# A change to a kernel

A Trainium2 kernel in raw Bass. Each change is traced through the code before it is run; then its result is given, and at the end why.

## The inputs

From the reference program:

~~~python
D_MODEL = 1024
BATCH = 1
SEQ = 256
DEPTH = 1
N_META = 16
EPS = 1e-6
SB_HEADS = 8
SB_HEAD_DIM = D_MODEL // 16
SB_WIDTH = SB_HEADS * SB_HEAD_DIM
SB_BLOCK = 128
GLA_HEADS = 4
GLA_DV = D_MODEL // 8
GLA_DK = GLA_DV // 2
GLA_WIDTH = GLA_HEADS * GLA_DV
GLA_KW = GLA_HEADS * GLA_DK
GLA_GATE_RANK = 16
GLA_TAU = 16.0
GLA_CHUNK = 64
MIX_WIDTH = SB_WIDTH + GLA_WIDTH
IN_SPLITS = [SB_WIDTH, SB_WIDTH, SB_WIDTH, GLA_KW, GLA_KW, GLA_WIDTH, GLA_WIDTH, GLA_GATE_RANK]
IN_COLS = sum(IN_SPLITS)
PEER_HEADS = 8
PEER_NKEYS = 128
PEER_TOPK = 16
PEER_QDIM = 128
PEER_HALF = PEER_QDIM // 2
N_EXPERTS = PEER_NKEYS * PEER_NKEYS
PEER_BLOCK = 256
N_HEADS = 8
HEAD_DIM = 128
ATTN_WIDTH = N_HEADS * HEAD_DIM
N_IDX_HEADS = 8
IDX_DIM = 64
TOPK_MAX = 256
CONV_WIDTH = D_MODEL
CONV_K = 3
D_FF = ((8 * D_MODEL // 3 + 255) // 256) * 256
Q_BLOCK = 128
IDX_SCALE = (N_IDX_HEADS ** -0.5) * (IDX_DIM ** -0.5)
PROJ_WIDTH = int(sum(_PROJ_SIZES))
_drawn_inputs = setup_inputs
def setup_inputs(seed=0):
    out = dict(first_inputs(seed))
    for name, value in second_inputs(seed + 1).items():
        if name != "x":
            out[name + "_2"] = value
    return out
def setup_inputs(seed=0):
    import zlib
    import numpy as np
    out = dict(_drawn_inputs(seed))
    spreads = {}
    factors = {'norm_ffn_g_2': 4.068, 'norm_final_g_2': 2.824}
    for name, (base, spread) in spreads.items():
        noise = np.random.default_rng([zlib.crc32(name.encode()), seed]).standard_normal(out[name].shape)
        drawn = base * np.exp(spread * noise) if base else spread * noise
        out[name] = __import__('jax').numpy.asarray(drawn.astype(out[name].dtype))
    for name, factor in factors.items():
        out[name] = (out[name] * factor).astype(out[name].dtype)
    return out
~~~

## The kernel

This version passes the check below. Parts that the changes do not touch are left out, as marked.

~~~python
import math
from contextlib import ExitStack
import numpy as np
import concourse.bass as bass
from concourse import mybir
F32 = mybir.dt.float32
F32R = mybir.dt.float32r
BF16 = mybir.dt.bfloat16
U32 = mybir.dt.uint32
ALU = mybir.AluOpType
ACT = mybir.ActivationFunctionType
AX = mybir.AxisListType
# ... lines 13 to 16 left out
REAL = 256
T = META + REAL
# ... lines 19 to 38 left out
D_FF = ((8 * D // 3 + 255) // 256) * 256
FF = D_FF // P
# ... lines 41 to 44 left out
RING = 4
LEAD = 2
def stages():
    counts = [("w_in_features", 16), ("w_in_values", 8), ("w_out", 8), ("w_peer_q", 8),
              ("w_in_2_features", 44),
              ("w_in_2_values", 8), ("w_in_2_gates", 16), ("w_conv_out_2", 8), ("w_attn_out_2", 8), ("w_out_2", 8),
              ("w_gate_up_2", 2 * D_FF // COLS), ("w_down_2", D_FF // COLS)]
# ... lines 52 to 56 left out
FIRST, COUNT, BLOCKS = stages()
# ... lines 58 to 69 left out
for _name, _n in (("w_in_features", 16), ("w_in_values", 12), ("w_out", 8), ("w_peer_q", 8),
                  ("w_in_2_features", 44), ("w_in_2_values", 12),
                  ("w_in_2_gates", 16), ("w_conv_out_2", 8), ("w_attn_out_2", 8), ("w_out_2", 8), ("w_gate_up_2", 2 * FF)):
# ... lines 73 to 84 left out
PAIR = 2 * META
OWN_FROM = 6
OWN = (0, 5, 10, 15, 20, 26, 32)
def build(nc, stream, rows_dram, small_dram, keys_dram, kiwi_dram, gain_dram, x_dram, gain_rows_dram, meta_2_dram, out_dram):
    with ExitStack() as ctx:
# ... lines 90 to 95 left out
        ring = sb("ring", [P, RING, BLOCK])
# ... lines 97 to 99 left out
        x_hi = sb("x_hi", [P, C * T], F32R)
# ... lines 101 to 119 left out
        x_parts = {n: (tokens_of(x_hi, n), tokens_of(x_lo, n)) for n in (T, REAL)}
# ... lines 121 to 126 left out
        def carve(sizes, offsets=None):
            at, parts = 0, {}
            for name, n in sizes:
                parts[name] = work[:, at:at + n]
                if offsets is not None:
# ... lines 132 to 179 left out
        for name, n in (("qp", PH * REAL), ("sc", CHAINS * 2 * NKEYS), ("v", 2 * TOPK), ("cand", SPREAD),
                        ("tv", SLOTS), ("gate", SLOTS), ("sum", CHAINS), ("rsum", CHAINS), ("ix", 2 * TOPK),
                        ("pos", TOPK), ("hi", TOPK), ("lo", TOPK), ("af", TOPK), ("bf", TOPK), ("row1", TOPK),
# ... lines 183 to 210 left out
        ffa = carve([("ffa", FF * REAL), ("sg", 2 * REAL), ("up", 2 * REAL), ("out", 2 * D), ("gain", D), ("final_sq", 2 * D), ("final", 4)])
        hidden = ffa["ffa"].rearrange("p (n t) -> p n t", n=FF)
# ... lines 213 to 219 left out
        block_begun, w_hi_ready, w_lo_ready = sem("block_begun"), sem("w_hi_ready"), sem("w_lo_ready")
        x_hi_ready, x_lo_ready = sem("x_hi_ready"), sem("x_lo_ready")
# ... lines 222 to 275 left out
        X_CONV, X_ATTN = X_MIX + 1, X_MIX + 2
        HIDDEN0 = 2 * (X_ATTN + 1)
        AT_MIXED, AT_FFN = C, 2 * C
        def split_hi(act, b, turn=None):
            if b >= BLOCKS:
                return
            t, k = (0, b % RING) if turn is None else (turn, b % RING)
            act.wait_ge(landed[k], t * 16 + 16 * (b // RING + 1))
            if turn is not None or b >= RING:
                act.wait_ge(block_begun, t * RING + (b - RING + 2))
            nc.scalar.activation(w_hi[:, k, :], ring[:, k, :], ACT.Copy).then_inc(w_hi_ready, 1)
        def split_lo(dve, b, turn=None):
            if b >= BLOCKS:
                return
            t, k = (0, b % RING) if turn is None else (turn, b % RING)
            dve.wait_ge(w_hi_ready, t * RING + (b + 1))
            nc.vector.tensor_tensor(w_lo[:, k, :], ring[:, k, :], w_hi[:, k, :].bitcast(F32),
                                    ALU.subtract).then_inc(w_lo_ready, 1)
        def operand_hi(act, n, src, ready, value, each=1, halves=(0, 1), parts=None):
            parts = parts or x_parts[src.shape[2]]
            for half in halves:
                if ready is not None:
                    act.wait_ge(ready, value + each * half)
                c = slice(4 * half, 4 * half + 4)
                nc.scalar.activation(parts[0][:, c, :], src[:, c, :], ACT.Copy).then_inc(x_hi_ready, 1)
        def operand_lo(dve, n, src, halves=(0, 1), parts=None):
            parts = parts or x_parts[src.shape[2]]
            for half in halves:
                dve.wait_ge(x_hi_ready, 2 * n + half + 1)
                c = slice(4 * half, 4 * half + 4)
                nc.vector.tensor_tensor(parts[1][:, c, :], src[:, c, :], parts[0][:, c, :].bitcast(F32),
                                        ALU.subtract).then_inc(x_lo_ready, 1)
        def bank_is_free(eng, g, turn=None):
            if turn is not None:
                eng.wait_ge(tile_taken[BANK[g]], turn + ORD[g])
# ... lines 311 to 324 left out
        def _(sp):
# ... lines 326 to 334 left out
            with sp.Fori(1, BLOCKS // RING) as i:
# ... lines 336 to 408 left out
        def _(pe):
# ... lines 410 to 414 left out
            def parts_ready(b, turn=0):
                pe.wait_ge(w_lo_ready, turn * RING + (b + 1))
            def column_block(b, g, tokens, turn=0, tile_turn=None, owed=False, operand=None, skip=0, parts=None, low_first=False):
                parts_ready(b, turn)
# ... lines 419 to 421 left out
                if operand is not None:
# ... lines 423 to 425 left out
                for n, (c, part) in enumerate(products):
                    w = w_lo if part == "lh" else w_hi
                    x = xl if part == "hl" else xh
                    if operand is not None and c % 4 == 0 and part != "lh":
                        pe.wait_ge(x_hi_ready if part == "hh" else x_lo_ready, 2 * operand + c // 4 + 1)
# ... lines 431 to 436 left out
            def columns(name, tokens, operand, owed=False):
                b0, g0, n = FIRST[name], TILE0[name], COUNT[name]
                looped = n // RING if n > 4 * RING else 0
                if looped:
                    for k in range(RING):
                        column_block(b0 + k, g0 + k, tokens, operand=operand if k == 0 else None)
                    with pe.Fori(1, looped) as i:
# ... lines 444 to 447 left out
            def value_blocks(name, between=None):
# ... lines 449 to 452 left out
                for n in range(COUNT[name] // 2):
# ... lines 454 to 456 left out
                    for j in range(3):
# ... lines 458 to 460 left out
                        for c in range(C):
                            hi = w_hi[:, k:k + 2, c * P:(c + 1) * P]
                            lo = w_lo[:, k:k + 2, c * P:(c + 1) * P]
                            if j == 0:
                                i = mm(out[0:PAIR], x_meta[:, c, :, :], hi, start=c == 0, stop=False)
                                if c == 0:
                                    i.then_inc(block_begun, 1)
                                last = mm(out[0:PAIR], x_meta[:, c, :, :], lo, start=False, stop=c == C - 1)
# ... lines 469 to 471 left out
                            mm(out, xh[:, c, at:at + P], hi, start=c == 0, stop=False)
                            mm(out, xh[:, c, at:at + P], lo, start=False, stop=False)
                            last = mm(out, xl[:, c, at:at + P], hi, start=False, stop=c == C - 1)
                        last.then_inc(tile_ready, 1)
                        if between is not None:
# ... lines 477 to 520 left out
            def head_scores(h):
                rows = slice(64 * (h % 2), 64 * (h % 2) + 64)
                q, k = feat[rows, h // 2, :], feat[rows, 4 + h // 2, :]
# ... lines 524 to 623 left out
            def mix_pass(k, step):
# ... lines 625 to 628 left out
                for c in ((4, 5, 6, 7), (0, 1), (2, 3))[step]:
                    for w, x in ((w_hi, mh), (w_hi, ml), (w_lo, mh)):
                        last = mm(out, w[:, slot, c * P:(c + 1) * P], x[:, c, :], start=step == 0 and first is None,
                                  stop=step == 2 and c == 3 and w is w_lo)
                        first = last if first is None else first
# ... lines 634 to 653 left out
            def key_scores(h):
# ... lines 655 to 657 left out
                for half in range(2):
                    rows = slice(64 * half, 64 * half + 64)
                    for t in range(2):
                        at = REAL * (h % 2) + P * t
                        last = mm(ps[:, 4 + half, at:at + P], qp[rows, h, t * P:t * P + P],
                                  keys_w[rows, h, :], start=True, stop=True)
# ... lines 664 to 769 left out
            def row_tile(b, t, turn=0, n=0):
                parts_ready(b, turn)
                pe.wait_ge(x_lo_ready, turn * RING + (n + 1))
                k = b % RING
                hi, lo = (x_hi[:, at:at + P] for at in (2 * k * REAL + P * t, (2 * k + 1) * REAL + P * t))
                first = None
                for x, w in ((hi, w_hi), (hi, w_lo), (lo, w_hi)):
                    for j in range(2):
                        last = mm(ps[:, 4 + 2 * t + j, :], x, w[:, k, 512 * j:512 * j + 512],
                                  start=False, stop=True, skip_group_check=True)
                        first = last if first is None else first
# ... lines 781 to 801 left out
            for n in range(16):
# ... lines 803 to 811 left out
                rows = slice(64 * (h % 2), 64 * (h % 2) + 64)
                mm(ps[:, 4 + n % 2, 0:seen], feat2[rows, QI + h // 2, META + P * t:META + P * t + P],
                   two["kidup"][rows, 0:seen], start=True, stop=True).then_inc(idx_ready, 1)
            for n in range(3, 11, 2):
                with pe.Fori(n, n + 2) as i:
# ... lines 817 to 882 left out
            with pe.Fori(1, 2 * FF // RING) as i:
                for k in range(RING):
                    column_block(b0 + k, g0 + k, REAL, i, i, parts=peer_x)
            b0, turns = FIRST["w_down_2"], FF // RING
            with pe.Fori(0, turns) as i:
                for k in range(RING):
                    first, _ = row_tile(b0 + k, 0, i, HIDDEN0 + k)
                    first.then_inc(block_begun, 1)
                    row_tile(b0 + k, 1, i, HIDDEN0 + k)
            for t in range(2):
                for k in range(turns * RING, FF):
                    _, last = row_tile(b0 + k, t, 0, HIDDEN0 + k)
                last.then_inc(down_ready, 1)
        @block.scalar
        def _(act):
# ... lines 898 to 903 left out
            def square(src, sq, piece):
                c = slice(2 * piece, 2 * piece + 2)
                a(sq[:, c, :], src[:, c, :], ACT.Square).then_inc(squares_ready, 1)
# ... lines 907 to 913 left out
            def take(g, out, tokens, turn=0, rows=P):
                act.wait_ge(tile_ready, turn + g + 1)
                a(out, bank_of(g)[0:rows, 0:tokens], ACT.Copy).then_inc(tile_taken[BANK[g]], 1)
            def ahead(b, turn=None):
                split_hi(act, b + LEAD, turn)
            def value_tiles(name, out):
                for n in range(COUNT[name] // 2):
                    ahead(FIRST[name] + 2 * n)
                    ahead(FIRST[name] + 2 * n + 1)
                    for j in range(n % 2, 3, 2):
                        rows = P if j else PAIR
                        take(TILE0[name] + 3 * n + j, out[0:rows, j, 2 * COLS * n:2 * COLS * (n + 1)], 2 * COLS, rows=rows)
# ... lines 926 to 1000 left out
            def head_squares(part, src, ready, at):
                act.wait_ge(ready, at)
                a(part, src, ACT.Square).then_inc(head_sq, 1)
            def head_root(k, part, src, width):
                act.wait_ge(head_sum, k + 1)
                a(part, src, ACT.Ln, scale=1.0 / width, bias=eps[:, 0:1]).then_inc(head_logged, 1)
# ... lines 1007 to 1013 left out
            for s in range(16):
# ... lines 1015 to 1018 left out
                else:
# ... lines 1020 to 1023 left out
                    if n % 2 == 0:
                        cols = VALUE_AT[n // 3]
                        rows = P if n % 3 else PAIR
                        take(TILE0["w_in_values"] + n, vtok[0:rows, n % 3, cols:cols + 2 * COLS], 2 * COLS, rows=rows)
# ... lines 1028 to 1153 left out
            def part_hi(at, half, tokens, signal):
                src, c = turned_part(half, tokens)
                act.wait_ge(tok_turned, at)
                a(x_parts[T][0][:, c, tokens], src, ACT.Copy).then_inc(signal, 1)
            def part_copy(half, tokens, signal, at):
                act.wait_ge(signal, at)
                src, c = turned_part(half, tokens)
                a(xn_late[:, c, tokens], src, ACT.Copy).then_inc(xn_copied, 1)
# ... lines 1162 to 1202 left out
            for half in range(2):
                part_hi(4 + half, half, slice(META + P, T), x_hi_ready)
            b0, g0 = FIRST["w_in_2_features"], TILE0["w_in_2_features"]
            ahead(b0)
            for half in range(2):
                part_copy(half, slice(META + P, T), x_lo_ready, 2 * X_MIX + half + 1)
# ... lines 1209 to 1223 left out
            for n in range(3, 11, 2):
                with act.Fori(n, n + 2) as i:
# ... lines 1226 to 1229 left out
            value_tiles("w_in_2_values", v2)
            stat = two["stat"]
            def probs(n):
                seen = META + P * (n // 8 + 1)
                act.wait_ge(masked_ready, n + 1)
                if n >= 2:
                    act.wait_ge(probs_turned, n - 1)
                a(pr[:, n % 2, META:META + seen], lm[:, n % 2, 0:seen], ACT.Exp, bias=stat[:, 16 + n:17 + n],
                  accum_out=stat[:, 32 + n:33 + n]).then_inc(probs_ready, 1)
            def turned(n):
                t = n // 8
                act.wait_ge(probs_turned, n + 1)
                if n >= 2:
                    act.wait_ge(attn_ready, n - 1)
                link(a(pT[0:PAIR, n % 2, 0:P], ps[0:PAIR, 5, 0:P], ACT.Copy))
                end = P * (t + 2)
                a(pT[:, n % 2, P:end], ps[:, 5, P:end], ACT.Copy).then_inc(turned_taken, 1)
            def outputs(n):
                t, q = n // 2, n % 2
                act.wait_ge(attn_ready, 4 * (n + 1))
                a(ya[:, 4 * q:4 * q + 4, P * t:P * t + P],
                  ps[:, 6 + n % 2, :].rearrange("p (h m) -> p h m", h=4), ACT.Copy).then_inc(attn_taken, 1)
            for n in range(18):
                if n < 16:
                    ahead(FIRST["w_in_2_gates"] + n)
                else:
                    ahead(FIRST["w_conv_out_2"] + n - 16)
                if n < 16:
                    probs(n)
                    take(TILE0["w_in_2_gates"] + n, feat2[:, GA + n, META:], REAL)
                if n == 15:
                    act.wait_ge(conv_ready, 1)
                    operand_hi(act, X_CONV, yc, None, 0)
                if n > 15:
                    take(TILE0["w_conv_out_2"] + n - 16, yco[:, n - 16, :], REAL)
                if 1 <= n < 17:
                    turned(n - 1)
                if n >= 2 and (n - 2) % 4 == 3:
                    outputs((n - 2) // 4)
            for n in range(2, 8):
                ahead(FIRST["w_conv_out_2"] + n)
                take(TILE0["w_conv_out_2"] + n, yco[:, n, :], REAL)
                if n == 2:
                    a(feat2[:, GA:GA + 16, META:], feat2[:, GA:GA + 16, META:], ACT.Sigmoid).then_inc(sigmoid_ready, 1)
                elif n in (4, 6):
                    act.wait_ge(attn_taken, 4)
                    operand_hi(act, X_ATTN, ya, None, 0, halves=(n // 2 - 2,), parts=peer_x)
            b = FIRST["w_attn_out_2"]
            split_hi(act, b + 2)
            nc.scalar.preload_act_table_set("natural_log_exp_and_others")
            split_hi(act, b + 3)
            for n in range(8):
                if n < 7:
                    split_hi(act, b + n + 4)
                act.wait_ge(mixed_ready, n + 1)
                a(x_parts[REAL][0][:, n, :], ya[:, n, :], ACT.Copy).then_inc(peer_hi, 1)
            split_hi(act, b + 11)
            b, gain_at = FIRST["w_out_2"], SMALL["norm_ffn"][0]
            for n in range(8):
                if n < 6:
                    split_hi(act, b + n + 4)
                tile_is_taken(act, TILE0["w_out_2"] + n)
                a(peer_x[0][:, n, :], res[:, n, META:], ACT.Copy,
                  scale=small[:, gain_at + n:gain_at + n + 1]).then_inc(peer_hi, 1)
                if n % 2:
                    square(res[:, :, META:], sq_r, n // 2)
            b0, g0 = FIRST["w_gate_up_2"], TILE0["w_gate_up_2"]
            ahead(b0)
            root(1)
            def gate_tiles(turn=None):
                t = 0 if turn is None else turn
                for k in range(RING):
                    if k or turn is not None:
                        ahead(b0 + k, t)
                    if k < 2:
                        g = g0 + k
                        act.wait_ge(tile_taken[BANK[g]], t + (ORD[g] + 1))
                        a(sg[:, k, :], sg[:, k, :], ACT.Silu).then_inc(gate_silu, 1)
            act.dma_start(ffa["gain"], gain_dram).then_inc(gain_landed, 16)
            gate_tiles()
# ... lines 1310 to 1318 stand in the diff
                row_operand(hidden[:, k, :], b0 + k)
            act.wait_ge(hidden_ready, FF)
            nc.scalar.preload_act_table_set("natural_log_exp_and_others")
            with act.Fori(1, FF // RING) as i:
                for k in range(RING):
                    row_operand(hidden[:, i * RING + k, :], b0 + k, i)
            for n in range(FF // RING * RING, FF):
                row_operand(hidden[:, n, :], b0 + n)
            for t in range(2):
                act.wait_ge(down_ready, t + 1)
                a(final_sq[:, t, :, :], ps[:, 4 + 2 * t:6 + 2 * t, :], ACT.Square,
                  accum_out=final_sum[:, t:t + 1]).then_inc(final_step, 1)
                act.wait_ge(final_step, 2 * t + 1)
                a(final_rstd[:, t:t + 1], final_sum[:, t:t + 1], ACT.Ln, scale=1.0 / D,
                  bias=eps[:, 0:1]).then_inc(final_step, 1)
                act.wait_ge(final_step, 2 * t + 2)
                a(final_rstd[:, t:t + 1], final_rstd[:, t:t + 1], ACT.Exp, scale=-0.5).then_inc(final_rooted, 1)
        @block.vector
        def _(dve):
            v = nc.vector
            steps = [0]
            def link(ins):
                steps[0] += 1
                ins.then_inc(vec_step, 1)
                dve.wait_ge(vec_step, steps[0])
            tt, ts, stt = v.tensor_tensor, v.tensor_scalar, v.scalar_tensor_tensor
            def fold(k, sq, piece):
                n = T if k == 0 else REAL
                dve.wait_ge(squares_ready, 4 * k + piece + 1)
                if piece:
                    link(tt(sq[:, 0:2, :], sq[:, 0:2, :], sq[:, 2 * piece:2 * piece + 2, :], ALU.add))
                if piece == 3:
                    tt(var[:, 0:n], sq[:, 0, :], sq[:, 1, :], ALU.add).then_inc(folded, 1)
                    dve.wait_ge(folded, k + 1)
            def norm(k, src, gain, dst, sq=None):
                n = T if k == 0 else REAL
                at = SMALL[gain][0]
                for piece in range(4):
                    if sq is not None:
                        fold(k, sq, piece)
                for half in range(2):
                    c = slice(4 * half, 4 * half + 4)
                    link(tt(dst[:, c, :], src[:, c, :], small[:, at + 4 * half:at + 4 * half + 4].unsqueeze(2)
                            .broadcast_to([P, 4, n]), ALU.mult))
                dve.wait_ge(root_ready, k + 1)
                for half in range(2):
                    c = slice(4 * half, 4 * half + 4)
                    tt(dst[:, c, :], dst[:, c, :], rstd[:, 0:n].unsqueeze(1).broadcast_to([P, 4, n]),
                       ALU.mult).then_inc(normed, 1)
            def take(g, out, tokens, turn=0, rows=P):
                dve.wait_ge(tile_ready, turn + g + 1)
                v.tensor_copy(out, bank_of(g)[0:rows, 0:tokens]).then_inc(tile_taken[BANK[g]], 1)
            def ahead(b, turn=None):
                split_lo(dve, b + LEAD, turn)
            def value_tiles(name, out):
                for n in range(COUNT[name] // 2):
                    ahead(FIRST[name] + 2 * n)
                    ahead(FIRST[name] + 2 * n + 1)
                    for j in range(1 - n % 2, 3, 2):
                        rows = P if j else PAIR
                        take(TILE0[name] + 3 * n + j, out[0:rows, j, 2 * COLS * n:2 * COLS * (n + 1)], 2 * COLS, rows=rows)
            for piece in range(4):
                fold(0, tokens_of(sq1, T), piece)
            for piece in range(4):
                dve.wait_ge(x_landed[piece], 16)
            dve.wait_ge(small_landed, 16)
            norm(0, res, "norm1", tokens_of(sq1, T))
            ahead(-2)
            operand_lo(dve, 0, tokens_of(sq1, T))
            dve.wait_ge(meta_hi, 1)
            tt(x_meta[:, :, 1, :], tokens_of(sq1, T)[:, :, 0:META], x_meta[:, :, 0, :].bitcast(F32),
               ALU.subtract).then_inc(meta_lo, 1)
            ahead(-1)
            def take_feature(n):
                take(n, feat[:, FEAT_AT[n], FEAT_SKIP[n]:], T - FEAT_SKIP[n])
            def gate_bias():
                dve.wait_ge(gate_logits_ready, 1)
                bg = SMALL["b_gate"][0]
                for j in range(2):
                    ts(gx[:, j, :], ps[:, 4 + j, 0:T], small[:, bg + j:bg + j + 1], None,
                       ALU.add).then_inc(gate_biased, 1)
            def cumulate():
                dve.wait_ge(gate_soft, 1)
                link(stt(gx, gx, 0.0, gl, ALU.min, ALU.subtract))
# ... lines 1403 to 1406 left out
                for j in range(2):
                    grp = bcum[:, j, META:].rearrange("p (i s) -> p i s", s=SUB)
                    link(tt(dq[:, j, :].rearrange("p (i s) -> p i s", s=SUB), grp,
                            grp[:, :, SUB // 2 - 1:SUB // 2].broadcast_to([P, SUBS, SUB]), ALU.subtract))
                ts(dq, dq, -CLAMP, CLAMP, ALU.max, ALU.min).then_inc(q_exp_in, 1)
            def decayed_queries():
# ... lines 1413 to 1415 left out
                for at, (q, e_at, j0, i) in enumerate(((qbd, dq, 0, SUBS), (qm, eqm, 0, SUBS), (qw, eqw, P, SUBS // 2))):
                    dve.wait_ge(q_exp, min(at, 1) + 1)
                    for e in range(2):
                        rows = slice(64 * e, 64 * e + 64)
                        stt(q[rows, :, :, e, :],
                            feat[rows, 8:10, META + j0:].rearrange("p j (i s) -> p j i s", s=SUB), GLA_DK ** -0.5,
                            e_at[rows, :, :].rearrange("p j (i s) -> p j i s", s=SUB), ALU.mult,
                            ALU.mult).then_inc(q_decayed, 1)
                dve.wait_ge(q_exp, 3)
                for r in (1, 0):
                    tt(km[:, :, r, :], km[:, :, 0, :], feat[:, 10:12, 0:META], ALU.mult).then_inc(k_wide, 1)
                tt(kx, kx, feat[:, 10:12, META:META + P], ALU.mult).then_inc(k_wide, 1)
# ... lines 1428 to 1435 left out
            def meta_keys():
                tiles_are_taken(dve, 8)
                for h in range(8):
                    rows = slice(64 * (h % 2), 64 * (h % 2) + 64)
                    i = v.tensor_copy(kbd[rows, h // 2, META * h:META * h + META], feat[rows, 4 + h // 2, 0:META])
                    link(i) if h < 7 else i.then_inc(kbd_ready, 1)
            def own_masks():
                dve.wait_ge(consts, CONSTS)
                dve.wait_ge(k_used, 2 * SUBS)
                for j in range(2):
                    for half in range(2):
                        cols = slice(2 * P * half, 2 * P * half + P)
                        tt(A[:, 2 * j:2 * j + 2, cols].rearrange("p e (i s) -> p e i s", s=SUB),
# ... lines 1449 to 1481 left out
            def log_weight(n, cols):
                dve.wait_ge(s_ready, n + 1)
                bank = 4 if n == 8 else 7
                tt(zm[:, n, 0:cols], zm[:, n, 0:cols], ps[:, bank, 0:cols], ALU.subtract).then_inc(d_ready, 1)
            def meta_value_blocks(half):
                cols = slice(256 * half, 256 * half + 256)
                dve.wait_ge(meta_values_ready, half + 1)
                tt(one["vbd"][:, cols], ps[:, 5, cols], one["bdm"][:, cols], ALU.mult).then_inc(vbd_ready, 1)
# ... lines 1490 to 1497 left out
            def gla_normed():
                dve.wait_ge(head_rooted, 1)
                tt(mix[:, 4:8, :], mix[:, 4:8, :], rh[:, 1, :].rearrange("p (h t) -> p h t", h=4),
# ... lines 1501 to 1508 left out
            def mixed_lo(c, at):
                dve.wait_ge(mix_hi, at)
                tt(x_parts[REAL][1][:, c, :], mix[:, c, :], x_parts[REAL][0][:, c, :].bitcast(F32),
                   ALU.subtract).then_inc(mix_lo, 1)
            for s in range(16):
# ... lines 1514 to 1517 left out
                else:
# ... lines 1519 to 1522 left out
                    if n % 2:
                        cols = VALUE_AT[n // 3]
                        rows = P if n % 3 else PAIR
                        take(TILE0["w_in_values"] + n, vtok[0:rows, n % 3, cols:cols + 2 * COLS], 2 * COLS, rows=rows)
# ... lines 1527 to 1550 left out
            def add_tile(name, n):
                g = TILE0[name] + n
                dve.wait_ge(tile_ready, g + 1)
                tt(res[:, n, META:], res[:, n, META:], bank_of(g)[:, 0:REAL], ALU.add).then_inc(
                    tile_taken[BANK[g]], 1)
            gain2 = SMALL["norm2"][0]
            def query_lo(c):
                dve.wait_ge(peer_hi, c + 1)
                stt(peer_x[1][:, c, :], res[:, c, META:], small[:, gain2 + c:gain2 + c + 1],
                    peer_x[0][:, c, :].bitcast(F32), ALU.mult, ALU.subtract).then_inc(peer_lo, 1)
# ... lines 1561 to 1574 left out
            def fold_squares():
                sq = tokens_of(sq1, REAL)
                for piece in range(1, 4):
                    dve.wait_ge(peer_squared, piece + 1)
                    link(tt(sq[:, 0:2, :], sq[:, 0:2, :], sq[:, 2 * piece:2 * piece + 2, :], ALU.add))
                tt(var[:, 0:REAL], sq[:, 0, :], sq[:, 1, :], ALU.add).then_inc(peer_folded, 1)
            R = route
            v1, v2_ = R["v"][:, 0:TOPK], R["v"][:, TOPK:2 * TOPK]
            ix, pos = R["ix"].bitcast(U32), R["pos"].bitcast(U32)
            hi, lo = R["hi"].bitcast(U32), R["lo"].bitcast(U32)
# ... lines 1585 to 1597 left out
            def route_step(c, step):
# ... lines 1599 to 1617 left out
                elif step == 5:
                    mark(ts(cand[:, 0:TOPK], v2_, v1[:, 0:1], None, ALU.add))
                    mark(tt(cand[:, TOPK:].rearrange("p (a b) -> p a b", b=8),
# ... lines 1621 to 1630 left out
                elif step == 10:
                    mark(v.max_index(pos[:, 8:16], tops[:, 8:16], cand))
                    ts(R["gate"][:, TOPK * c:TOPK * c + TOPK], tops, tops[:, 0:1], None,
                       ALU.subtract).then_inc(tops_shifted, 1)
                elif step == 11:
                    mark(ts(hi, pos, 3, None, ALU.logical_shift_right))
                    mark(ts(lo, pos, 7, None, ALU.bitwise_and))
                elif step == 12:
                    mark(ts(R["af"], hi, -1.0, 0.0, ALU.add, ALU.max))
                    mark(ts(R["row1"], hi, 1.0, 8.0, ALU.is_equal, ALU.mult))
                elif step == 13:
                    mark(tt(R["bf"], lo, R["row1"], ALU.add))
                    mark(tt(eq1, spread(R["af"]), digits, ALU.is_equal))
                elif step == 14:
                    mark(tt(eq1, eq1, spread_keys(ix[:, 0:TOPK]), ALU.mult))
                    mark(tt(eq2, spread(R["bf"]), digits, ALU.is_equal))
                elif step == 15:
                    mark(v.tensor_reduce(R["i1"], eq1, AX.X, ALU.add))
                    mark(tt(eq2, eq2, spread_keys(ix[:, TOPK:]), ALU.mult))
# ... lines 1650 to 1687 left out
            def scale_sums(t):
                dve.wait_ge(row_used, SLOTS // 2 * (t + 1))
                dve.wait_ge(gains_landed, 32)
                tt(R["scaled"], ps[:, (2, 4)[t]:(2, 4)[t] + 2, :].rearrange("p b n -> p (b n)"), gain_f,
# ... lines 1692 to 1711 left out
            def part_lo(half, tokens, ready, at, signal):
                if tokens.stop == META:
                    src, c = ps[:, 6, 0:C * META].rearrange("p (c t) -> p c t", c=C), slice(0, C)
                else:
                    src, c = ps[:, 6 + half, :].rearrange("p (c t) -> p c t", c=4), slice(4 * half, 4 * half + 4)
                dve.wait_ge(ready, at)
                tt(x_parts[T][1][:, c, tokens], src, x_parts[T][0][:, c, tokens].bitcast(F32),
                   ALU.subtract).then_inc(signal, 1)
# ... lines 1720 to 1723 left out
            for n in range(SLOTS):
# ... lines 1725 to 1758 left out
                elif k == 34:
                    dve.wait_ge(meta_hi, 2)
                    tt(x_meta[:, :, 1, :], xn_late[:, :, 0:META], x_meta[:, :, 0, :].bitcast(F32),
                       ALU.subtract).then_inc(meta_lo, 1)
# ... lines 1763 to 1766 left out
            for half in range(2):
                part_lo(half, slice(META + P, T), x_hi_ready, 2 * X_MIX + half + 1, x_lo_ready)
# ... lines 1769 to 1777 left out
            for t in range(2):
                seen = META + P * (t + 1)
                for h in range(IDX_HEADS):
# ... lines 1781 to 1788 left out
                    if h:
                        link(tt(score[:, t, 0:seen], score[:, t, 0:seen], out, ALU.add))
                part = score[:, t, P * t:seen]
                link(tt(part, part, two["vis"], ALU.add))
            top8 = two["top8"]
            b = b0 + 12
            for t in range(2):
# ... lines 1796 to 1806 left out
                link(tt(part, part, two["vis"], ALU.add))
            at = SMALL["conv"][0]
            u = feat2[:, CU:CU + 8, :]
            for c in range(C):
# ... lines 1811 to 1815 left out
                link(tt(u[:, c, SKIP_2[CU]:], u[:, c, SKIP_2[CU]:], feat2[:, CC + c, SKIP_2[CU]:], ALU.mult))
# ... lines 1817 to 1820 left out
                i = tt(yc[:, c, :], yc[:, c, :], feat2[:, CB + c, META:], ALU.mult)
                link(i) if c < C - 1 else i.then_inc(conv_ready, 1)
            for n in range(b, b0 + COUNT["w_in_2_features"]):
                ahead(n)
            value_tiles("w_in_2_values", v2)
            stat = two["stat"]
            def mask_logits(n):
                t = n // 8
                seen = META + P * (t + 1)
                dve.wait_ge(logits_ready, n + 1)
                if n >= 2:
                    dve.wait_ge(probs_ready, n - 1)
                m = lm[:, n % 2, 0:seen]
                link(stt(m, ps[:, 4, 0:seen], HEAD_DIM ** -0.5, selb[:, t, 0:seen], ALU.mult, ALU.add))
                link(v.tensor_reduce(stat[:, n:n + 1], m, AX.X, ALU.max))
                ts(stat[:, 16 + n:17 + n], stat[:, n:n + 1], -1.0, None, ALU.mult).then_inc(masked_ready, 1)
            def scale_probs(n):
                seen = META + P * (n // 8 + 1)
                dve.wait_ge(probs_ready, n + 1)
                link(v.reciprocal(stat[:, 48 + n:49 + n], stat[:, 32 + n:33 + n]))
                link(ts(pr[:, n % 2, 0:META], pr[:, n % 2, META:PAIR], stat[:, 48 + n:49 + n], None, ALU.mult))
                m = pr[:, n % 2, META:META + seen]
                ts(m, m, stat[:, 48 + n:49 + n], None, ALU.mult).then_inc(probs_scaled, 1)
            mask_logits(0)
            for n in range(16):
                ahead(FIRST["w_in_2_gates"] + n)
                scale_probs(n)
                if n < 15:
                    mask_logits(n + 1)
            operand_lo(dve, X_CONV, yc)
            for n in range(8):
                ahead(FIRST["w_conv_out_2"] + n)
            dve.wait_ge(mix_lo_read, 2)
            operand_lo(dve, X_ATTN, ya, parts=peer_x)
            dve.wait_ge(sigmoid_ready, 1)
            def mixed_lo_2(c):
                dve.wait_ge(peer_hi, AT_MIXED + c + 1)
                tt(x_parts[REAL][1][:, c, :], ya[:, c, :], x_parts[REAL][0][:, c, :].bitcast(F32),
                   ALU.subtract).then_inc(peer_lo, 1)
            b = FIRST["w_attn_out_2"]
            split_lo(dve, b + 2)
            split_lo(dve, b + 3)
            for n in range(8):
                if n == 7:
                    dve.wait_ge(mix_lo_read, 3)
                    for c in range(4):
                        mixed_lo_2(c)
                g = TILE0["w_attn_out_2"] + n
                dve.wait_ge(tile_ready, g + 1)
                gated = tt(yc[:, n, :], bank_of(g)[:, 0:REAL], feat2[:, GA + n, META:], ALU.mult)
                gated.then_inc(tile_taken[BANK[g]], 1)
                dve.wait_ge(tile_taken[BANK[g]], ORD[g] + 1)
                dve.wait_ge(conv_gated, n + 1)
                tt(ya[:, n, :], yc[:, n, :], yco[:, n, :], ALU.add).then_inc(mixed_ready, 1)
                if n < 7:
                    split_lo(dve, b + n + 4)
            for c in range(4, C):
                dve.wait_ge(mixed_ready, c + 1)
                mixed_lo_2(c)
            split_lo(dve, b + 11)
            gain_at = SMALL["norm_ffn"][0]
            def ffn_lo(c):
                dve.wait_ge(peer_hi, AT_FFN + c + 1)
                stt(peer_x[1][:, c, :], res[:, c, META:], small[:, gain_at + c:gain_at + c + 1],
                    peer_x[0][:, c, :].bitcast(F32), ALU.mult, ALU.subtract).then_inc(peer_lo, 1)
            b = FIRST["w_out_2"]
            for n in range(8):
                if n == 7:
                    dve.wait_ge(mix_lo_read, 4)
                    for c in range(4):
                        ffn_lo(c)
                add_tile("w_out_2", n)
                if n < 6:
                    split_lo(dve, b + n + 4)
                if n in (4, 6):
                    fold(1, tokens_of(sq_late, REAL), n // 2 - 1)
            for c in range(4, C):
                ffn_lo(c)
            b0, g0 = FIRST["w_gate_up_2"], TILE0["w_gate_up_2"]
            fold(1, tokens_of(sq_late, REAL), 0)
# ... lines 1901 to 1907 stand in the diff
                        ahead(b0 + k, i)
                    g = g0 + k
                    if k < 2 and turn is not None:
                        dve.wait_ge(hidden_ready, i * 2 + (k - 1))
                    dve.wait_ge(tile_ready, i * RING + (g + 1))
                    tt(sg[:, k, :] if k < 2 else up[:, k - 2, :], bank_of(g)[:, 0:REAL], rstd[:, 0:REAL],
                       ALU.mult).then_inc(tile_taken[BANK[g]], 1)
                    if k > 1:
                        dve.wait_ge(tile_taken[BANK[g]], i + (ORD[g] + 1))
# ... lines 1917 to 1933 stand in the diff
                row_operand(hidden[:, n, :], HIDDEN0 + n, b0 + n)
            dve.wait_ge(gain_landed, 16)
            for t in range(2):
                dve.wait_ge(final_rooted, t + 1)
                for j in range(2):
                    part = slice(512 * j, 512 * j + 512)
                    stt(out_tok[:, t, part], ps[:, 4 + 2 * t + j, :], final_rstd[:, t:t + 1], ffa["gain"][:, part],
                        ALU.mult, ALU.mult).then_inc(out_ready, 1)
def columns_to_blocks(w):
    n = w.shape[1]
    return w.reshape(C, P, n // COLS, COLS).transpose(2, 1, 0, 3).reshape(n // COLS, P, BLOCK)
def rows_to_blocks(w):
    return w.reshape(-1, P, BLOCK)
def kernel(**inputs):
    import concourse.bacc as bacc
    from concourse.bass_utils import run_bass_kernel_spmd
    a = {k: np.asarray(v) for k, v in inputs.items()}
    w1, w2 = a["w_in"][0], a["w_in_2"][0]
    o1 = np.cumsum([0, 512, 512, 512, 256, 256, 512, 512, 16])
    o2 = np.cumsum([0, 1024, 1024, 1024, 512, 64, 8, 1024, 1024, 1024, 1024, 1024])
    def cut(w, o, *ids):
        return np.concatenate([w[:, o[i]:o[i + 1]] for i in ids], axis=1)
    gate = a["w_gate_2"][0].reshape(D, FF // 2, 1, 2 * COLS)
    up = a["w_up_2"][0].reshape(D, FF // 2, 1, 2 * COLS)
    gate_up = np.concatenate([gate, up], axis=2).reshape(D, 2 * D_FF)
    stream = np.concatenate([
        columns_to_blocks(cut(w1, o1, 4, 3, 1, 0, 6)),
        columns_to_blocks(cut(w1, o1, 5, 2)),
        columns_to_blocks(a["w_out"][0]),
        columns_to_blocks(a["w_peer_q"][0]),
        columns_to_blocks(cut(w2, o2, 3, 6, 8, 7, 1, 0)),
        columns_to_blocks(cut(w2, o2, 2)),
        columns_to_blocks(cut(w2, o2, 9, 10)),
        columns_to_blocks(a["w_conv_out_2"][0]),
        columns_to_blocks(a["w_attn_out_2"][0]),
        columns_to_blocks(a["w_out_2"][0]),
        columns_to_blocks(gate_up),
        rows_to_blocks(a["w_down_2"][0]),
    ], axis=0)
    assert stream.shape == (BLOCKS, P, BLOCK)
    def features(w):
        return w.reshape(C, P, -1).transpose(1, 0, 2).reshape(P, -1)
    ki, wi = cut(w2, o2, 4), cut(w2, o2, 5)
    keys = np.concatenate([a["sub_keys1"][0].transpose(2, 0, 1), a["sub_keys2"][0].transpose(2, 0, 1)])
    parts = {
        "glr": features(cut(w1, o1, 7)),
        "gate_up": np.concatenate([a["w_gate_up"][0]] * (P // GLA_RANK)),
        "norm1": features(a["norm1_g"][0]), "norm2": features(a["norm2_g"][0]),
        "norm_ffn": features(a["norm_ffn_g_2"][0]),
        "sb_norm": a["sb_norm_g"][0].reshape(4, P).T, "gla_norm": a["gla_norm_g"][0].reshape(4, P).T,
        "b_gate": a["b_gate_up"][0].reshape(2, P).T,
        "conv": a["conv_w_2"][0].reshape(CONV_K * C, P).T,
    }
    small = np.concatenate([parts[k].reshape(P, n) for k, (_, n) in SMALL.items()], axis=1)
    tokens = np.concatenate([a["meta_tokens"], a["x"][0]])
    arrays = {"stream": stream, "rows": np.concatenate([a["expert_u"][0], a["expert_v"][0]], axis=1), "small": np.ascontiguousarray(small),
              "keys": np.ascontiguousarray(keys.reshape(P, -1)),
              "kiwi": np.ascontiguousarray(features(np.concatenate([ki, ki, wi], axis=1))),
              "gain": np.ascontiguousarray(np.broadcast_to(a["norm_final_g_2"], (P, D))),
              "gain_rows": np.ascontiguousarray(np.broadcast_to(
                  np.concatenate([a["norm_f_g"], a["norm_mix_g_2"][0]]), (P, 2 * D))),
              "meta_2": a["meta_tokens_2"],
              "tokens": np.ascontiguousarray(features(tokens.T))}
    nc = bacc.Bacc("TRN2", target_bir_lowering=False, num_devices=1,
                   dynamic_dma_scratch_size=2048)
    dram = {k: nc.dram_tensor(f"in_{k}", v.shape, F32, kind="ExternalInput").ap() for k, v in arrays.items()}
    out = nc.dram_tensor("out_dram", (P, C * REAL), F32, kind="ExternalOutput").ap()
    build(nc, dram["stream"], dram["rows"], dram["small"], dram["keys"], dram["kiwi"], dram["gain"], dram["tokens"], dram["gain_rows"], dram["meta_2"], out)
    r = run_bass_kernel_spmd(nc, [{f"in_{k}": v for k, v in arrays.items()}], core_ids=[0])
    got = r.results[0]["out_dram"]
    return np.ascontiguousarray(got.reshape(P, 2, D).transpose(1, 0, 2)).reshape(1, REAL, D)
~~~

## The check

Each version is built for the chip and then run in the instruction-level simulator with its race detector on. The run must end, and the outputs must be finite and agree with the reference within bounds. A version can fail by a data race, a semaphore race, a deadlock, NaN or inf, wrong values, a read of memory that it has not written, or a refusal by the build. The simulator fills memory that was never written with NaN and refuses most reads of bytes that still belong to an earlier tile. The race detector takes semaphore waits and drains, with what follows from them, as order. Queue order serves between TensorE's matmuls and transposes, except in the row-tile case below; on another engine it does not order a compute instruction's write after an earlier compute instruction's read, whatever the distance. It also counts as data races, when nothing orders them, two engines on one PSUM bank and 32-partition quadrant, reads included; two matmuls from different row tiles of one tiling mode into one bank and quadrant; and two Pool instructions in which different Q7 cores both read or both write the same 16 partitions, the cores being counted from each operand's start partition. A wait on an engine's compute instruction covers its earlier compute instructions. Most reads of SBUF or PSUM bytes last written under another tensor's name are refused, padding included.

## Change 1, to the kernel above

~~~diff
--- before.py
+++ after.py
@@ -1310,9 +1310,9 @@
             with act.Fori(1, FF // 2) as i:
                 gate_tiles(i)
             def row_operand(src, b, turn=None):
-                ahead(b, turn)
                 k = b % RING
                 a(x_hi[:, 2 * k * REAL:(2 * k + 1) * REAL], src, ACT.Copy).then_inc(x_hi_ready, 1)
+                ahead(b, turn)
             b0 = FIRST["w_down_2"]
             for k in range(RING):
                 act.wait_ge(hidden_ready, k + 1)
@@ -1901,7 +1901,16 @@
             fold(1, tokens_of(sq_late, REAL), 3)
             ahead(b0)
             dve.wait_ge(root_ready, 2)
-            def hidden_tiles(turn=None):
+            def row_lo(src, n, b, turn=None):
+                k, t = b % RING, 0 if turn is None else turn
+                dve.wait_ge(x_hi_ready, t * RING + (n + 1))
+                hi, lo = slice(2 * k * REAL, (2 * k + 1) * REAL), slice((2 * k + 1) * REAL, (2 * k + 2) * REAL)
+                tt(x_hi[:, lo], src, x_hi[:, hi].bitcast(F32), ALU.subtract).then_inc(x_lo_ready, 1)
+            def row_operand(src, n, b, turn=None):
+                row_lo(src, n, b, turn)
+                ahead(b, turn)
+            d0 = FIRST["w_down_2"]
+            def hidden_tiles(turn=None, rows=False):
                 i = 0 if turn is None else turn
                 for k in range(RING):
                     if k or turn is not None:
@@ -1917,17 +1926,18 @@
                         dve.wait_ge(gate_silu, i * 2 + (k - 1))
                         tt(hidden[:, i * 2 + (k - 2), :], up[:, k - 2, :], sg[:, k - 2, :],
                            ALU.mult).then_inc(hidden_ready, 1)
+                        if rows:
+                            row_lo(hidden[:, k - 2, :], HIDDEN0 + k - 2, d0 + k - 2)
             hidden_tiles()
-            with dve.Fori(1, FF // 2) as i:
+            with dve.Fori(1, FF // 2 - 1) as i:
                 hidden_tiles(i)
-            def row_operand(src, n, b, turn=None):
-                k, t = b % RING, 0 if turn is None else turn
-                dve.wait_ge(x_hi_ready, t * RING + (n + 1))
-                hi, lo = slice(2 * k * REAL, (2 * k + 1) * REAL), slice((2 * k + 1) * REAL, (2 * k + 2) * REAL)
-                tt(x_hi[:, lo], src, x_hi[:, hi].bitcast(F32), ALU.subtract).then_inc(x_lo_ready, 1)
-                ahead(b, turn)
-            b0 = FIRST["w_down_2"]
-            with dve.Fori(0, FF // RING) as i:
+            hidden_tiles(FF // 2 - 1, rows=True)
+            b0 = d0
+            for k in range(2):
+                ahead(b0 + k)
+            for k in range(2, RING):
+                row_operand(hidden[:, k, :], HIDDEN0 + k, b0 + k)
+            with dve.Fori(1, FF // RING) as i:
                 for k in range(RING):
                     row_operand(hidden[:, i * RING + k, :], HIDDEN0 + k, b0 + k, i)
             for n in range(FF // RING * RING, FF):
~~~

### Trace

1. Hunks in order.
 - Scalar `row_operand`: the `ACT.Copy` into `x_hi` slot k, with its `x_hi_ready` increment, now precedes `ahead(b, turn)`, which writes `w_hi`.
 - Vector: `row_lo` and `row_operand` are defined before `hidden_tiles`. `d0` is new, and `hidden_tiles` gains `rows`.
 - `hidden_tiles` with `rows`: after each of the two `hidden` products comes a `row_lo` for hidden 0 or 1, touching `x_hi`, `x_hi_ready` and `x_lo_ready`.
 - The vector loop is `Fori(1, FF // 2 - 1)`, then one unrolled turn. Then `ahead` for 0 and 1, `row_operand` for 2 and 3, and the row loop from 1.

2. Numbers. 8·1024//3 = 2730, so D_FF = 2816 and FF = 22. FF//2 = 11 and FF//RING = 5. Call the first gate/up block G; d0 = G+44. The printed counts before `w_down_2` sum to 176, a multiple of 4, so `b % RING` equals k for d0+k. From G to d0+19, block N's first matmul brings `block_begun` to N+1.

3. Does the turn count still match? Vector runs turn 0, then 1..9 in the loop, then 10 unrolled: 11 turns, as PE (`Fori(1, 2 * FF // RING)`) and scalar (`Fori(1, FF // 2)`) do. With i = 10, hidden indices are 20 and 21, and the waits on `hidden_ready` are 19 and 20, the counts left by turn 9. `b0` inside `hidden_tiles` is read at call time and is reassigned only after the last call, so it still means G.

4. Sequence of `split_lo`. Turn 10 gives G+42..G+45, that is, up to d0+1. The two bare `ahead` calls give d0+2 and d0+3; rows 2 and 3 give d0+4 and d0+5; loop turns 1..4 give d0+6..d0+21. Rows 20 and 21 ask for d0+22 and d0+23, which return at `b >= BLOCKS`. Every block comes once and in order, so `w_lo_ready` keeps its meaning.

5. Can the vector engine stall at the first new `row_lo`? At k=2 of turn 10 it waits for `x_hi_ready >= HIDDEN0+1`. Scalar must first finish its turn 10: two Silus on tiles already taken, then `split_hi` of G+44 and G+45. The latter needs `block_begun >= G+43`, block G+42 begun; vector has already taken that tile. Ring slot 1 for G+45 formerly held G+41, whose `split_lo` is long done. Scalar then waits `hidden_ready >= 1` and copies. With the scalar reorder, this copy needs no further split. The wait is met.

6. The k=3 `row_lo` waits for HIDDEN0+2. Scalar must first run `ahead(d0)`: `split_hi(d0+2)` with `block_begun >= d0`, block G+43 begun. Vector has consumed tile 43 before this point. Ring slot 2's old block G+42 was split at k=0 of this turn. SP's exact waits are left out, but no printed dependence places the slot's release later. Scalar then copies hidden 1. The wait is met.

7. Next, vector's `ahead(d0)` and `ahead(d0+1)` need `w_hi_ready` at d0+3 and d0+4. `split_hi(d0+3)` wants `block_begun >= d0+1`, so block d0 must begin. PE wants `x_lo_ready >= HIDDEN0+1` and `w_lo_ready >= d0+1`; both are already posted. Row 2: scalar copies after `split_hi(d0+3)`, then `split_hi(d0+4)` wants block d0+1 begun, with x_lo HIDDEN0+2 and w_lo d0+2 both posted. Row 3: `split_hi(d0+5)` wants block d0+2, whose low operand and `w_lo` have just been supplied. The chain advances one block per step and has no cycle.

8. Does the earlier scalar copy overwrite an `x_hi` slot still being read? Copy of row R used to follow `block_begun >= d0+R`. It now follows the previous row's wait, `>= d0+R-1`: block d0+R-2 has begun. The Trainium skill's TensorE page says matmuls complete in program order, so both token halves of block d0+R-3 and before are complete. The slot belonged to d0+R-4.
 - First reuse, R=4: the previous `ahead(d0+3)` waits for d0+3, block d0+2 begun, so d0 is finished.
 - Middle, R=9: `ahead` for row 8 waits for d0+8, block d0+7 begun; slot 1's block d0+5 is finished.
 - Last, R=20 and 21: the last effective wait is row 19's, d0+19, so block d0+18 has begun and d0+17 is finished. Slots 0 and 1 last served d0+16 and d0+17.
 The margin of row 21 is zero blocks, yet its previous reader is covered.

9. The low slot has the same readers. `row_lo` waits for that row's `x_hi_ready`, posted by a scalar instruction behind the wait above, so the order carries over.

10. First use of the `x_hi` slots: who reads `x_hi` before? The printed gate/up loop uses `parts=peer_x`; the earlier `w_out_2` operand was in `x_parts[REAL]`. Scalar's copy waits for gate products, whose tiles follow all `w_out_2` matmuls on PE. `peer_x` is separate storage from `x_hi` as used: `ffn_lo` fills it while `x_hi` is being multiplied. Eight slots of 256 columns end at 2048, within C·T = 2176.

11. Are `hidden` 0 and 1 visible to the vector reads? They were written in turn 0; scalar waited `hidden_ready >= k+1` and vector waits on scalar's result. Rows 2 and 3 come likewise. Later rows follow `hidden_ready >= 22` on scalar. The `up` and `sg` slots in turn 10 keep waits 19 and 20, so their reuse is unchanged.

12. PSUM: PE may now start block d0, writing banks 4 and 5 and then 6 and 7, while vector reads tile 43. All gate/up turns reuse the four banks of g0..g0+3. The BANK table is left out. Side work elsewhere uses `ps[:, 4..7]` beside running tiles, which points to 0..3 for tiles. Even if it did not, the block d0 wait on low operand 0 posts after tile 42, so only tile 43's bank would be exposed. Nothing printed places it in 4..7.

13. Does an early `split_hi` overwrite `w_hi` still in use? `split_hi` keeps its own `block_begun` wait, and `split_lo` follows `w_hi_ready`; neither wait moved. Operand types in `row_lo` are as before, both inputs in SBUF on all partitions.

14. Weighing: the riskiest new access is scalar's earlier write of `x_hi` slot k, closed by the previous row's `act.wait_ge(block_begun, t * RING + (b - RING + 2))`. The new vector waits inside turn 10 are met by scalar without needing later vector work. Remaining doubt lies in the unseen BANK table and SP waits. The forecast is a pass.

Verdict before the run: it passes the check (chance of passing: 90 in 100).

### Result

The version passed the check.

## Why change 1 passed

A near version failed with a data race:

~~~text
RaceCondition: Single-core race (core 0)
WRITE(ring) without proper synchronization with prior op READ(ring) which is DVE instruction #1704, but this WRITE is only synchronized with DVE instructions through #1703. The current op is SDMA packets on HWDGE queue of SP (qSPDynamicHW) engines 0,1,2,3,4,5,6,7,8,9,10,11,12,13,14,15 (#189 on engine 0).
Prior Instruction I-12577 : DVE TensorTensor wait:S[w_hi_ready]>=178 out=[dt.float32r@w_lo_set+1024:[[4096, 128], [1, 1024]]] in=[dt.float32@ring_set+1024:[[4096, 128], [1, 1024]], dt.float32@w_hi_set+1024:[[4096, 128], [1, 1024]]] op=AluOpType.subtract  update:S[w_lo_ready]++1
[cut]
~~~

From that version to this one:

~~~diff
--- before.py
+++ after.py
@@ -1902,9 +1902,11 @@
             ahead(b0)
             dve.wait_ge(root_ready, 2)
-            def row_operand(src, n, b, turn=None):
+            def row_lo(src, n, b, turn=None):
                 k, t = b % RING, 0 if turn is None else turn
                 dve.wait_ge(x_hi_ready, t * RING + (n + 1))
                 hi, lo = slice(2 * k * REAL, (2 * k + 1) * REAL), slice((2 * k + 1) * REAL, (2 * k + 2) * REAL)
                 tt(x_hi[:, lo], src, x_hi[:, hi].bitcast(F32), ALU.subtract).then_inc(x_lo_ready, 1)
+            def row_operand(src, n, b, turn=None):
+                row_lo(src, n, b, turn)
                 ahead(b, turn)
             d0 = FIRST["w_down_2"]
@@ -1926,5 +1928,5 @@
                            ALU.mult).then_inc(hidden_ready, 1)
                         if rows:
-                            row_operand(hidden[:, k - 2, :], HIDDEN0 + k - 2, d0 + k - 2)
+                            row_lo(hidden[:, k - 2, :], HIDDEN0 + k - 2, d0 + k - 2)
             hidden_tiles()
             with dve.Fori(1, FF // 2 - 1) as i:
@@ -1932,4 +1934,6 @@
             hidden_tiles(FF // 2 - 1, rows=True)
             b0 = d0
+            for k in range(2):
+                ahead(b0 + k)
             for k in range(2, RING):
                 row_operand(hidden[:, k, :], HIDDEN0 + k, b0 + k)
~~~

The risk is the order of the vector engine's `split_lo` calls. `w_lo_ready` is a bare count: `parts_ready` waits for `b + 1`, which names block b only if the splits run in block order. With `FIRST["w_down_2"]` = 176, the last gate/up turn splits 174, 175, 176 and 177. This version calls only `row_lo` inside that turn and leaves `ahead(b0 + k)` for `range(2)` until after it, so 178 and 179 follow 177.

The near version called `row_operand` at k = 2. Its `ahead(d0)` split block 178 just before k = 3 split block 177. The message's pair fits: the instruction waiting for `S[w_hi_ready]>=178` on `ring_set+1024` is the split of block 177 in slot 1, #1704. The last covered one, #1703, is then the split of 178. Its increment was the 178th, so it could stand in for block 177, and the ring slot was reloaded too soon. The SP wait is left out, so that link is likely.

The deciding rule, that a count names a block only in issue order, comes from the code.

The scalar reorder holds too: row R's copy follows the wait for 176 + R − 1, which leaves the slot's previous reader finished. For rows 20 and 21 that is row 19's wait.

The trace in hindsight. The forecast was right. Step 4 decided it: it lists the splits one by one and finds "Every block comes once and in order", which is exactly what the near version broke. Step 8 closes the other real risk, the earlier scalar copy, down to row 21. Steps 6, 10 and 12 rest partly on left-out lines: the SP waits, the `w_out_2` matmuls with the storage of `peer_x`, and the BANK table, which step 12 guessed. The pass settles these doubts for the simulator's check only; a run on the chip is not run.

To carry over. When a call that also advances a counted stream is moved into a loop that advances the same stream, list the block numbers in issue order; a wait for `b + 1` protects block b only while they ascend without a swap.
